# A change to a kernel

A Trainium2 kernel in raw Bass. Each change is traced through the code before it is run; then its result is given, and at the end why.

## The inputs

From the reference program:

~~~python
D_MODEL = 1024
BATCH = 1
SEQ = 1024
DEPTH = 1
PLE_DIM = 256
EPS = 1e-6
HG_HEADS = 4
HG_DK = 128
HG_DV = 128
HG_WIDTH = HG_HEADS * HG_DK
HG_CHUNK = 64
RET_HEADS = 4
RET_DK = 128
RET_DV = 256
RET_QK_WIDTH = RET_HEADS * RET_DK
RET_V_WIDTH = RET_HEADS * RET_DV
RET_CHUNK = 128
ROPE_BASE = 10000.0
IN_SPLITS = [HG_WIDTH, HG_WIDTH, HG_WIDTH, HG_WIDTH,
             RET_QK_WIDTH, RET_QK_WIDTH, RET_V_WIDTH, RET_V_WIDTH,
             D_MODEL, D_MODEL]
IN_TOTAL = sum(IN_SPLITS)
N_GROUPS = 4
EXPERTS_PER_GROUP = 8
N_EXPERTS = N_GROUPS * EXPERTS_PER_GROUP
TOP_K_IN_GROUP = 2
D_EXPERT = 256
kernel_name = 'hybrid_hgrn2_retention_hmoe_block'
_drawn_inputs = setup_inputs
def setup_inputs(seed: int = 0) -> dict:
    key = jax.random.key(seed)
    ks = jax.random.split(key, 24)
    f32 = jnp.float32
    def nrm(k, shape, fan):
        return jax.random.normal(k, shape, f32) * (fan ** -0.5)
    def gain(k, shape):
        return 1.0 + 0.02 * jax.random.normal(k, shape, f32)
    return {
        'x': jax.random.normal(ks[0], (BATCH, SEQ, D_MODEL), f32),
        'p': jax.random.normal(ks[1], (DEPTH, BATCH, SEQ, PLE_DIM), f32),
        'mix_norm': gain(ks[2], (DEPTH, D_MODEL)),
        'w_in': nrm(ks[3], (DEPTH, D_MODEL, IN_TOTAL), D_MODEL),
        'hg_lb_logits': 0.5 * jax.random.normal(ks[4], (DEPTH + 1, HG_WIDTH), f32),
        'hg_norm': gain(ks[5], (DEPTH, HG_DV)),
        'ret_norm': gain(ks[6], (DEPTH, RET_DV)),
        'w_branch_a': nrm(ks[7], (DEPTH, HG_WIDTH, D_MODEL), HG_WIDTH),
        'w_branch_b': nrm(ks[8], (DEPTH, RET_V_WIDTH, D_MODEL), RET_V_WIDTH),
        'w_out': nrm(ks[9], (DEPTH, D_MODEL, D_MODEL), D_MODEL),
        'ffn_norm': gain(ks[10], (DEPTH, D_MODEL)),
        'w_router_group': nrm(ks[11], (DEPTH, D_MODEL, N_GROUPS), D_MODEL),
        'b_router_group': 0.01 * jax.random.normal(ks[12], (DEPTH, N_GROUPS), f32),
        'w_router_expert': nrm(ks[13], (DEPTH, D_MODEL, N_EXPERTS), D_MODEL),
        'b_router_expert': 0.01 * jax.random.normal(ks[14], (DEPTH, N_EXPERTS), f32),
        'w_expert_gate': nrm(ks[15], (DEPTH, N_EXPERTS, D_MODEL, D_EXPERT), D_MODEL),
        'w_expert_up': nrm(ks[16], (DEPTH, N_EXPERTS, D_MODEL, D_EXPERT), D_MODEL),
        'w_expert_down': nrm(ks[17], (DEPTH, N_EXPERTS, D_EXPERT, D_MODEL), D_EXPERT),
        'ple_norm': gain(ks[18], (DEPTH, D_MODEL)),
        'w_ple_gate': nrm(ks[19], (DEPTH, D_MODEL, D_MODEL), D_MODEL),
        'w_ple_proj': nrm(ks[20], (DEPTH, PLE_DIM, D_MODEL), PLE_DIM),
        'final_norm': gain(ks[21], (D_MODEL,)),
    }
def setup_inputs(seed=0):
    import zlib
    import numpy as np
    out = dict(_drawn_inputs(seed))
    spreads = {}
    factors = {'hg_norm': 10.97,
     'ret_norm': 11.892,
     'b_router_group': 6.343,
     'b_router_expert': 14.468,
     'ple_norm': 64.0,
     'final_norm': 7.563,
     'ffn_norm': 3.167}
    for name, (base, spread) in spreads.items():
        noise = np.random.default_rng([zlib.crc32(name.encode()), seed]).standard_normal(out[name].shape)
        drawn = base * np.exp(spread * noise) if base else spread * noise
        out[name] = __import__('jax').numpy.asarray(drawn.astype(out[name].dtype))
    for name, factor in factors.items():
        out[name] = (out[name] * factor).astype(out[name].dtype)
    return out
~~~

## The kernel

This version passes the check below. Parts that the changes do not touch are left out, as marked.

~~~python
from contextlib import ExitStack
import numpy as np
import concourse.bass as bass
import concourse.mybir as mybir
F32 = mybir.dt.float32
F32R = mybir.dt.float32r
F16 = mybir.dt.float16
I32 = mybir.dt.int32
ALU = mybir.AluOpType
ACT = mybir.ActivationFunctionType
AX = mybir.AxisListType
P = 128
S = 1024
D = 1024
KT = D // P
TT = S // P
HALF = 512
# ... lines 18 to 36 left out
GROUPS, PER_GROUP = 4, 8
EXPERTS = GROUPS * PER_GROUP
DE = 256
# ... lines 40 to 45 left out
CHUNK = 2048
# ... lines 47 to 56 left out
    def __init__(self, eng, sem, base=0):
        self.eng, self.sem, self.base, self.n = eng, sem, base, 0
# ... lines 59 to 62 left out
    def wait(self, n=None):
# ... lines 64 to 74 left out
def at(i, n):
    return isinstance(i, int) and i == n
# ... lines 77 to 100 left out
    def sem(self, name):
        self.sems.append(self.nc.alloc_semaphore(f"{self.stage}_{name}"))
        return self.sems[-1]
# ... lines 104 to 110 left out
        mm = nc.tensor.matmul(out, sl, mh, start=False, stop=(k == n - 1))
# ... lines 112 to 143 left out
def normalised_values(nc, dram, kept):
# ... lines 145 to 151 left out
    LATE, EARLY_ROWS = slice(S // 2, S), slice(0, S // 2)
    PARTS = ("T4", "T1", "S1", "S4", "B22", "S2", "T2", "S3", "T3")
    PRODUCTS = ("A12.B21", "A11.B11", "A22.T4", "S1.T1", "S4.B22", "S2.T2", "S3.T3")
# ... lines 155 to 161 left out
    with Memory(nc, "vals") as m:
        values, hT_hi, hT_lo, ident = kept["values"], kept["hT_hi"], kept["hT_lo"], kept["ident"]
# ... lines 164 to 186 left out
        w_hi_ok, w_lo_ok, full = m.sem("w_hi_ok"), m.sem("w_lo_ok"), m.sem("full")
        stored = [m.sem("stored_act"), m.sem("stored_dve")]
        copies_in = {name: m.sem(f"{name}_in") for name in ("B11", "B21", "B12", "B22")}
# ... lines 190 to 214 left out
        rows_of = {"B11": (3, 0), "B21": (1, 2)}
        s1_raw = values[:, HK:KT, HG_W + W:VW]
        raws = {"T4": [in_rows(t) for t in rows_of["B21"]], "T1": [in_rows(t) for t in rows_of["B11"]],
# ... lines 218 to 227 left out
        LEFT, RIGHT = slice(0, HK), slice(HK, KT)
        plain = {"A11": (LEFT, LATE), "A12": (RIGHT, LATE), "A21": (LEFT, EARLY_ROWS), "A22": (RIGHT, EARLY_ROWS)}
        def operand(name):
            if name in plain:
                return hT_hi[:, plain[name][0], plain[name][1]], hT_lo[:, plain[name][0], plain[name][1]]
            if name == "B11":
# ... lines 234 to 244 left out
        def done_at(product, place=3):
            return TT + 4 * PRODUCTS.index(product) + place + 1
        def out_of(name, j):
            row, col = {"C11": (HK, 0), "C12": (HK, W), "C21": (0, 0), "C22": (0, W)}[name]
            return values[:, row + j, HG_W + col:HG_W + col + W]
        def chain(j):
            return spread[:, j, :]
        def quarter(n):
            return slice(n * KQ, (n + 1) * KQ)
        def half_of(half):
            return slice(4 * half, 4 * half + 4)
# ... lines 256 to 265 left out
        def store_before(eng, g):
            if g >= 4:
                eng.wait_ge(stored[g % 2], (g - 4) // 2 + 1)
        kept["vals_full"], kept["vals_done"] = full, done_at("S3.T3")
        kept["vals_stored"] = stored[1]
        @block.sync
        def _(sp):
# ... lines 273 to 276 left out
            def load_first(n):
                cols = slice(0, AHEAD_T * P)
                sp.dma_start(raw[:, quarter(n), cols], xT_rows[:, quarter(n), cols]).then_inc(first_in[n], 16)
            def load_xT(t):
                cols = slice(t * P, (t + 1) * P)
# ... lines 282 to 287 left out
            def load_rows(name, first_k):
                for h, t in enumerate(rows_of[name]):
                    sp.wait_ge(summed, row_of(t))
                    ks = slice(first_k + 2 * h, first_k + 2 * h + 2)
                    sp.dma_start(in_rows(t), w_rows[:, ks, RV:RV + W]).then_inc(copies_in[name], 16)
            def load_area(name, area, first_k):
                sp.wait_ge(full, AHEAD_T)
                for h in range(2):
                    ks = slice(first_k + 2 * h, first_k + 2 * h + 2)
# ... lines 297 to 310 left out
            sp.dma_start(ident[:], dram["ident"]).then_inc(ident_in, 16)
# ... lines 312 to 326 left out
            load_rows("B11", 0)
            load_area("B22", b22_raw, HK)
            load_rows("B21", HK)
            sp.wait_ge(full, done_at("S1.T1"))
# ... lines 331 to 333 left out
        def _(act):
            def weights(n):
                act.wait_ge(w_in[n], 32)
                act.wait_ge(full, AHEAD_T)
                nc.scalar.copy(w_hi[:, 1, quarter(n), :], w_raw[:, 1, quarter(n), :]).then_inc(w_hi_ok, 1)
            def part_high(name, summed_at=None, room=0):
                if room:
                    act.wait_ge(full, room)
# ... lines 342 to 345 left out
            def keep(name, product, j):
                act.wait_ge(full, done_at(product, j))
                nc.scalar.copy(out_of(name, j), sums[:, j, :]).then_inc(stored[0], 1)
# ... lines 349 to 368 left out
            def store(t):
                act.wait_ge(full, t + 1)
                out, src = values[:, t, 0:W], sums[:, t % 4, :]
                if t < AHEAD_T:
                    act.wait_ge(rstd_ok, row_of(t))
                    nc.scalar.activation(out, src, ACT.Copy, scale=stat[:, 3, t:t + 1]).then_inc(stored[0], 1)
                    return
                nc.scalar.copy(out, src).then_inc(stored[0], 1)
# ... lines 377 to 410 left out
            keep("C11", "A12.B21", 0)
            high(2)
            for j in range(1, 4):
                keep("C11", "A12.B21", j)
# ... lines 415 to 420 left out
            part_high("S4", "S4 half {} step 1", done_at("A11.B11"))
            act.wait_ge(copies_in["B22"], 32)
            part_high("B22", None, done_at("A22.T4"))
            for j in range(4):
                keep("C22", "S1.T1", j)
            part_high("S2", "S2 half {} step 1", done_at("S1.T1"))
# ... lines 427 to 429 left out
            part_high("S3", "S3 half {} step 2", done_at("S4.B22"))
# ... lines 431 to 436 left out
        def _(dve):
# ... lines 438 to 442 left out
            def part_low(name, room=0):
                if room:
                    dve.wait_ge(full, room)
# ... lines 446 to 460 left out
            def weight_sums():
                dve.wait_ge(copies_in["B12"], 32)
                dve.wait_ge(copies_in["B11"], 32)
# ... lines 464 to 467 left out
                dve.wait_ge(full, TT)
# ... lines 469 to 475 left out
            def second_sums():
                dve.wait_ge(full, done_at("A11.B11"))
                for h in range(2):
                    V.tensor_tensor(raws["S2"][h], raws["S1"][h], half_of_plain(hT_hi, "A11", h),
                                    ALU.subtract).then_inc(sum_ok, 1)
                for h in range(2):
                    dve.wait_ge(sum_ok, sum_at(f"S2 half {h} step 0"))
                    V.tensor_tensor(raws["S2"][h], raws["S2"][h], half_of_plain(hT_lo, "A11", h),
# ... lines 484 to 497 left out
            def third_sums():
                dve.wait_ge(full, done_at("S1.T1"))
                for h in range(2):
                    V.tensor_tensor(raws["S3"][h], half_of_plain(hT_hi, "A11", h), half_of_plain(hT_hi, "A21", h),
                                    ALU.subtract).then_inc(sum_ok, 1)
                for n, (name, op) in enumerate((("A11", ALU.add), ("A21", ALU.subtract))):
# ... lines 504 to 507 left out
            def join(name, src, j):
                V.tensor_tensor(out_of(name, j), src, out_of(name, j), ALU.add).then_inc(stored[1], 1)
# ... lines 510 to 524 left out
            def diagonal(t):
# ... lines 526 to 531 left out
                V.tensor_scalar(diag[:, j % 2, :], ident[:], stat[:, 3, t:t + 1], None, ALU.mult).then_inc(diag_ok, 1)
# ... lines 533 to 549 left out
            def store(t):
                dve.wait_ge(full, t + 1)
                out, src = values[:, t, 0:W], sums[:, t % 4, :]
                if t < AHEAD_T:
                    dve.wait_ge(rstd_ok, row_of(t))
                    V.tensor_scalar(out, src, stat[:, 3, t:t + 1], None, ALU.mult).then_inc(stored[1], 1)
                    return
                V.tensor_copy(out, src).then_inc(stored[1], 1)
# ... lines 558 to 606 left out
            first_sum(1)
            low(1)
            scale(2)
            first_sum(2)
            low(2)
            weight_sums()
# ... lines 613 to 628 stand in the diff
            part_low("S3")
            part_low("T3")
            for place, j in enumerate(FOLLOWED):
                dve.wait_ge(full, done_at("S2.T2", place))
                dve.wait_ge(stored[0], 16 + j + 1)
                join("C12", chain(j), j)
# ... lines 635 to 638 left out
            for place, j in enumerate(FOLLOWED):
                dve.wait_ge(full, done_at("S3.T3", place))
                join("C21", chain(j), j)
                join("C22", chain(j), j)
        @block.tensor
        def _(pe):
# ... lines 645 to 655 left out
            def one_step(t, k):
# ... lines 657 to 663 left out
                if k == KT - 1:
                    mm.then_inc(full, 1)
# ... lines 666 to 681 left out
            def product(name, out, j, begin=True, spread_at=None):
                left, right = name.split(".")
                (ah, al), (bh, bl) = operand(left), operand(right)
                cols = slice(j * P, (j + 1) * P)
# ... lines 686 to 693 left out
                mm.then_inc(full, 1)
            def quarters():
# ... lines 696 to 701 left out
                for j in range(4):
                    product("A11.B11", chain(j), j)
                pe.wait_ge(part_lo_ok, part_at("T4", 1))
                for j in range(4):
                    pe.wait_ge(hT_lo_ok, scaled_at(j, 1))
                    pe.wait_ge(stored[0], 4 + j + 1)
                    product("A22.T4", sums[:, j, :], j)
                pe.wait_ge(part_lo_ok, part_at("S1", 1))
                for j in range(4):
                    pe.wait_ge(stored[0], 8 + j + 1)
                    product("S1.T1", sums[:, j, :], j)
                pe.wait_ge(part_lo_ok, part_at("B22", 1))
                for j in range(4):
                    pe.wait_ge(stored[0], 12 + j + 1)
                    product("S4.B22", sums[:, j, :], j, begin=False)
                pe.wait_ge(part_lo_ok, part_at("T2", 1))
                for j in FOLLOWED:
                    pe.wait_ge(stored[1], 4 + j + 1)
                    product("S2.T2", chain(j), j, begin=False)
                pe.wait_ge(part_lo_ok, part_at("T3", 1))
                for place, j in enumerate(FOLLOWED):
                    pe.wait_ge(stored[1], 8 + place + 1)
                    product("S3.T3", chain(j), j, begin=False)
                pe.wait_ge(stored[1], 12 + 4)
# ... lines 726 to 734 left out
def project_block(nc, pe, ring, kept, i, u, sums, per_done, halves=(0, 1)):
    pe.wait_ge(ring.lo_ok, 2 * i + u + 1)
    for half in halves:
        cols = slice(half * HALF, (half + 1) * HALF)
        mm = three_passes(nc, sums[:, half, :],
                          [(ring.hi[:, u, k, :], ring.lo[:, u, k, :], kept["hT_hi"][:, k, cols],
                            kept["hT_lo"][:, k, cols]) for k in range(KT)])
    if 1 in halves:
        mm.then_inc(per_done, 1)
def hgrn_heads(nc, dram, kept):
# ... lines 745 to 747 left out
    with Memory(nc, "hgrn") as m:
        raw, swapped, copied, swap_ok = kept["raw"], kept["swapped"], kept["copied"], kept["swap_ok"]
# ... lines 750 to 763 left out
        consts, bound_d, bound, zeroed = m.sem("consts"), m.sem("bound_d"), m.sem("bound"), m.sem("zeroed")
        projected, sig, f_ok, k_ok = m.sem("projected"), m.sem("sig"), m.sem("f_ok"), m.sem("k_ok")
        q_ok, q_scaled, total_ok, up = m.sem("q_ok"), m.sem("q_scaled_ok"), m.sem("total_ok"), m.sem("up")
        paired, masked = m.sem("paired"), m.sem("masked")
# ... lines 768 to 772 left out
        values, ident = kept["values"], kept["ident"]
# ... lines 774 to 795 left out
        def _(sp):
# ... lines 797 to 805 left out
            exchange_halves(sp, raw, swapped, copied, swap_ok, 0)
        @block.scalar
        def _(act):
# ... lines 809 to 832 left out
            def retention_copy(u):
                act.wait_ge(projected, 2 * HG_HEADS + u + 1)
                nc.scalar.copy(raw[:, 1 - u], sums[:, 1 - u].rearrange("p a b -> p (a b)")).then_inc(copied, 1)
# ... lines 836 to 862 left out
        def _(dve):
            dve.wait_ge(kept["vals_full"], kept["vals_done"])
            nc.vector.memset(scores[:], 0.0).then_inc(zeroed, 1)
            nc.vector.memset(state[:, 0, :], 0.0).then_inc(zeroed, 1)
            nc.vector.memset(lb[:, 3, :], 0.0).then_inc(zeroed, 1)
            dve.wait_ge(consts, 32)
            nc.vector.tensor_tensor(lb[:, 0, :], logits[:, 0, :], logits[:, 1, :], ALU.subtract).then_inc(bound_d, 1)
            dve.wait_ge(zeroed, 3)
# ... lines 871 to 885 left out
            def scale(i, n):
                h = 1 << (n - 1)
                of_lower, of_upper = even_odd(total(i, h))
                dve.wait_ge(paired, PAIRED * i + n + 1)
# ... lines 890 to 898 left out
            def mask(i, n):
                level = NL - n
                dve.wait_ge(paired, PAIRED * i + n + 1)
# ... lines 902 to 949 left out
        def _(pe):
            def piece(i, u, n, steps=(0, 1, 2, 3)):
# ... lines 952 to 962 left out
                cols = slice(half * HALF, (half + 1) * HALF)
# ... lines 964 to 974 left out
            def pair(i, n):
# ... lines 976 to 990 left out
                mm.then_inc(paired, 1)
            def keys(i, half):
                if half == 0:
                    pe.wait_ge(up, UP * i + UP)
                for j in range(4):
                    t = 4 * half + j
                    mm = nc.tensor.transpose(turned[half][:, j, :], K[:, i % 2, t * P:(t + 1) * P], ident[:])
# ... lines 998 to 1031 left out
            pe.wait_ge(zeroed, 3)
# ... lines 1033 to 1057 left out
def exchange_halves(sp, raw, swapped, copied, swap_ok, i):
    H = P // 2
    sp.wait_ge(copied, 2 * i + 2)
    sp.dma_start(swapped[0:H], raw[H:P]).then_inc(swap_ok, 16)
    sp.dma_start(swapped[H:P], raw[0:H]).then_inc(swap_ok, 16)
def retention_heads(nc, dram, kept):
    NC = TT
    with Memory(nc, "reten") as m:
# ... lines 1066 to 1068 left out
        raw, swapped, copied, swap_ok = kept["raw"], kept["swapped"], kept["copied"], kept["swap_ok"]
# ... lines 1070 to 1084 left out
        consts, zeroed = m.sem("consts"), m.sem("zeroed")
# ... lines 1086 to 1090 left out
        paired, scored = m.sem("paired"), m.sem("scored")
# ... lines 1092 to 1097 left out
        values, ident = kept["values"], kept["ident"]
# ... lines 1099 to 1129 left out
        def _(sp):
# ... lines 1131 to 1136 left out
            def head(i):
                if i:
                    sp.wait_ge(rot_ok, 2 * i)
                    exchange_halves(sp, raw, swapped, copied, swap_ok, i)
# ... lines 1141 to 1155 left out
        def _(act):
            def copies(i, u):
# ... lines 1158 to 1160 left out
                nc.scalar.copy(raw[:, u, :], sums[:, u].rearrange("p a b -> p (a b)")).then_inc(copied, 1)
# ... lines 1162 to 1210 left out
        def _(dve):
            to = Steps(dve, T_sum)
            dve.wait_ge(kept["hgrn_out_ok"], 2 * HG_HEADS)
            nc.vector.memset(state[:, 0, :], 0.0).then_inc(zeroed, 1)
            dve.wait_ge(zeroed, 1)
            def by_cos(i):
                dve.wait_ge(copied, 2 * i + 2)
# ... lines 1218 to 1224 left out
            def head(i):
                def score(half):
                    dve.wait_ge(paired, 2 * i + half + 1)
# ... lines 1228 to 1249 left out
                def T_begin():
                    if i:
                        dve.wait_ge(T_out[0], 32 * i)
                    T_make(3, 0, (B12[0], B11[0], ALU.subtract), (B12[1], ALU.add), (B11[1], ALU.subtract))
# ... lines 1254 to 1269 left out
                B11, B12, B21, B22 = ([kept[name][:, 4 * k + i, r * HALF:(r + 1) * HALF].bitcast(F32)
# ... lines 1271 to 1294 left out
                if i + 1 == RET_HEADS:
                    dve.wait_ge(reduced, parts_before(RET_HEADS))
                    for cols, width in ((slice(0, HG_HEADS), HG_DV), (slice(HG_HEADS, HEADS - 1), RET_DV)):
# ... lines 1298 to 1328 left out
        def _(pe):
            def project(i, u, halves=(0, 1)):
                if 0 in halves:
                    pe.wait_ge(copied, 2 if i == 1 else 2 * i - 1 + u)
# ... lines 1333 to 1337 left out
            def head(i):
                def keys(half):
# ... lines 1340 to 1346 left out
                    for j in range(4):
                        mm = nc.tensor.transpose(keys_ps[:, j, :], chunk(rot[:, 1, :], 4 * half + j), ident[:])
                    mm.then_inc(k_turned, 1)
                def pair(half):
# ... lines 1351 to 1356 left out
                    mm.then_inc(paired, 1)
# ... lines 1358 to 1378 left out
                if i == 0:
                    project(1, 0)
                    project(1, 1, (0,))
                    pe.wait_ge(zeroed, 1)
# ... lines 1383 to 1403 left out
def gate_heads(nc, dram, kept):
    NJ = VW // P
    HG_BLOCKS = HG_W // P
    PLAIN, PARTS, SLOTS_W = 4, 7, 4
    GATED = (NJ - PLAIN) // 2
    COUPLES = GATED + KT
    with Memory(nc, "gate") as m:
        values, y_hi, y_lo, ident = kept["values"], kept["y_hi"], kept["y_lo"], kept["ident"]
        hT_hi, hT_lo = kept["hT_hi"], kept["hT_lo"]
        rstd, rstd_ok = kept["rstd"], kept["rstd_ok"]
        board = Board(nc, kept["start"])
# ... lines 1415 to 1473 left out
        def _(sp):
# ... lines 1475 to 1499 left out
            last = PARTS * (COUPLES - 1)
            sp.wait_ge(w_lo_ok, last + 6)
            sp.dma_start(ring.raw[:, 0, 0:4], dram["w_a"].rearrange("(k p) c -> p k c", p=P)[:, :, 0:P]).then_inc(merge_asked[0], 16)
            sp.wait_ge(w_lo_ok, last + 7)
            sp.dma_start(ring.raw[:, 1], dram["w_b"].rearrange("(k p) c -> p k c", p=P)[:, :, 0:P]).then_inc(merge_asked[1], 16)
        @block.scalar
        def _(act):
# ... lines 1507 to 1563 left out
            for p in range(COUPLES):
                last = p + 1 == COUPLES
# ... lines 1566 to 1571 left out
                if last:
# ... lines 1573 to 1576 left out
                if not last:
# ... lines 1578 to 1589 left out
                if not last:
# ... lines 1591 to 1593 left out
        def _(dve):
# ... lines 1595 to 1671 left out
            for p in range(COUPLES):
                last = p + 1 == COUPLES
# ... lines 1674 to 1685 left out
                if last:
# ... lines 1687 to 1691 left out
                if not last:
# ... lines 1693 to 1703 left out
                if not last:
# ... lines 1705 to 1709 left out
                if not last:
# ... lines 1711 to 1713 left out
        def _(pe):
            def turn(t):
# ... lines 1716 to 1718 left out
                for j in range(TT):
                    mm = nc.tensor.transpose(turned[:, t % 2, j, :], values[:, j, t * P:(t + 1) * P], ident[:])
# ... lines 1721 to 1755 left out
    def at(self, name, kib, shape, dt=F32):
        return self.nc.alloc_sbuf_tensor_at(f"two_{name}", shape, dt, offset=self.start + int(kib * 1024))
# ... lines 1758 to 1802 left out
def second_part(nc, dram, kept, out):
    KA, KB = HG_W // P, RET_V // P
    R = GROUPS + EXPERTS
# ... lines 1806 to 1808 left out
    last = KT - 1
    with Memory(nc, "two") as m:
        board = Board(nc, kept["start"])
        ident = kept["ident"]
        m.sb("room", [P, int(ROOM * 256)])
        banks = m.ps("banks", [P, 8, HALF])
# ... lines 1815 to 1820 left out
        multiplied, gated, merged_ok = (m.sem(n) for n in ("multiplied", "gated", "merged_ok"))
# ... lines 1822 to 1828 left out
        wo_parts = [(0, slice(0, KQ2)), (0, slice(KQ2, KT)), (HALF, slice(0, KT))]
# ... lines 1830 to 1840 left out
        whole = board.at("whole", 72, [P, 2, KT, P])
# ... lines 1842 to 1844 left out
        w_r = board.at("w_r", 144, [P, KT, R])
        bias = board.at("bias", 145.125, [P, R])
# ... lines 1847 to 1855 left out
        earlier = board.at("earlier", 150.9375, [P, P])
        best, empty = board.at("best", 207.0625, [P, 4]), board.at("empty", 207.09375, [P, E])
        onehot = board.at("onehot", 184, [P, 2, T, P], F16)
        logits = board.at("logits", 200, [P, T, R])
# ... lines 1860 to 1870 left out
        cnt_i, cnt_j, more = board.at("cnt_i", 204.75, [P, E], I32), board.at("cnt_j", 204.875, [P, E], I32), board.at("more", 205, [P, E])
        incl, excl = board.at("incl", 205.125, [P, E]), board.at("excl", 205.25, [P, E])
        g4s = board.at("g4s", 205.375, [P, T, G])
        stat = board.at("stat", 205.5, [P, 8, T])
        ple_gain = board.at("ple_gain", 205.75, [P, KT])
        consts, late_consts = m.sem("consts"), m.sem("late_consts")
# ... lines 1877 to 1882 stand in the diff
        slots_mm, slots_ok = m.sem("slots_mm"), m.sem("slots_ok")
        chunks = ExpertRing(nc, m, board)
        x = board.at("x", 0, [P, XS, D])
        xT_hi, xT_lo = zip(*((board.at(f"xT_hi{u}", 16 + 8 * u, [P, KT, P], F32R),
                              board.at(f"xT_lo{u}", 20 + 8 * u, [P, KT, P], F32R)) for u in range(2)))
        y = board.at("y", 32, [P, YS, D])
# ... lines 1889 to 1891 left out
        zeroed = m.sem("zeroed")
# ... lines 1893 to 1937 left out
        rows_in, stored = [m.sem(f"rows_in{u}") for u in range(2)], [m.sem(f"stored{u}") for u in range(2)]
# ... lines 1939 to 1944 left out
        LAST_PARTS = [(slice(0, HALF), 2), (slice(HALF, HALF + 256), 3), (slice(HALF + 256, D), 4)]
        marks = {}
# ... lines 1947 to 1973 left out
        def further(eng, n, before, body, after=None):
# ... lines 1975 to 1983 left out
        def _(dve):
# ... lines 1985 to 1993 left out
            def gated_by(c, n, half=None):
# ... lines 1995 to 1997 left out
                dve.wait_ge(multiplied, products(c, n, 1 if half is None else half))
# ... lines 1999 to 2021 left out
            for c in range(last):
                tile(c)
            wo_split(0, slice(0, KQ2), 1)
            gated_by(last, 0)
            def last_half(half):
                cols = slice(half * HALF, (half + 1) * HALF)
                gated_by(last, 1, half)
                dve.wait_ge(gated, 2 * last + 2 + half)
                V.tensor_tensor(sig[:, 0, cols], sig[:, 0, cols], sig[:, 1, cols], ALU.add).then_inc(merged_ok, 1)
                dve.wait_ge(last_hi_ok, half + 1)
                V.tensor_tensor(m_lo[:, last, cols], sig[:, 0, cols], m_hi[:, last, cols].bitcast(F32),
# ... lines 2033 to 2035 left out
            steps = Steps(dve, placed)
# ... lines 2037 to 2053 left out
            def logit(t):
                dve.wait_ge(routed, t + 1)
                dve.wait_ge(rstd_ok, t + 1)
                link(V.scalar_tensor_tensor(out=logits[:, t, :], in0=banks[:, 2, (t % 2) * 64:(t % 2) * 64 + R],
                                            scalar=stat[:, 4, t:t + 1], in1=bias[:], op0=ALU.mult, op1=ALU.add))
                marks["logit", t] = steps.n
# ... lines 2060 to 2066 left out
            def choose_group(a, b):
                n = b - a
                Lg = logits[:, a:b, 0:G]
                Le = logits[:, a:b, G:R].rearrange("p t (g n) -> p t g n", g=G)
# ... lines 2071 to 2074 left out
            def choose_experts(a, b):
# ... lines 2076 to 2087 left out
                marks["either", a] = steps.n
            def carry(a, b):
# ... lines 2090 to 2094 left out
                marks["since", a] = steps.n
# ... lines 2096 to 2101 left out
            def place_rows(a, b):
# ... lines 2103 to 2106 left out
                marks["onehot", a] = steps.n
            wo_split(1, slice(0, 2), 2)
            wo_split(1, slice(2, KQ2), 3)
# ... lines 2110 to 2112 left out
            V.tensor_tensor(w_r[:], w_r[:], bc(gain_col[:], 2, R), ALU.mult).then_inc(gained_r, 1)
# ... lines 2114 to 2116 left out
            for q in range(4, 8):
                evict(q)
                if q == 4:
                    wo_split(2, slice(0, 4), 4)
                if q == 5:
                    wo_split(2, slice(4, 8), 5)
# ... lines 2123 to 2126 left out
            def gained_row(t, half):
                cols = slice(half * HALF, (half + 1) * HALF)
# ... lines 2129 to 2132 left out
            for t in range(TT - 1):
# ... lines 2134 to 2139 left out
                if t == 4:
                    choose_experts(0, 4)
                    carry(1, 5)
                if t == 5:
                    place_ranks(0, 4, 1)
                    place_rows(0, 4)
# ... lines 2146 to 2152 stand in the diff
                    choose_group(4, 6)
            t = TT - 1
            gained_row(t, 0)
            evict(8 + t)
            gained_row(t, 1)
            def place_middle():
# ... lines 2159 to 2161 left out
            logit(t)
# ... lines 2163 to 2179 left out
            def first_x_lo():
                for half, (ready, done) in enumerate(((first_hi, first_lo), (xT_hi_ok, xT_lo_ok))):
                    dve.wait_ge(ready, 1)
                    ks = slice(4 * half, 4 * half + 4)
# ... lines 2184 to 2189 left out
            def weight_logits():
                link(V.tensor_tensor(g4s[:], logits[:, :, 0:G], bc(gmax[:], 2, G), ALU.subtract))
                link(V.tensor_tensor(den[:], m2[:], m1[:], ALU.subtract))
                marks["exps"] = steps.n
# ... lines 2194 to 2261 left out
            def over_place():
# ... lines 2263 to 2270 left out
                marks["owners"] = v.n
# ... lines 2272 to 2285 left out
                marks["over"] = v.n
# ... lines 2287 to 2307 left out
            def add_experts(t):
                u = t % 2
                if t == 0:
# ... lines 2311 to 2315 left out
                    for half in range(2):
                        cols = slice(half * HALF, (half + 1) * HALF)
# ... lines 2318 to 2326 left out
            def low(t):
                if t == 0:
                    for half in range(2):
                        dve.wait_ge(t_hi_ok, half + 1)
                        ks = slice(4 * half, 4 * half + 4)
# ... lines 2332 to 2342 left out
            def mix(t):
# ... lines 2344 to 2348 left out
                for half in range(2):
                    cols = slice(half * HALF, (half + 1) * HALF)
# ... lines 2351 to 2355 left out
            def last_mix():
                t, u = TT - 1, (TT - 1) % 2
                dve.wait_ge(early_back, LOADED + 16 * len(EARLY))
                dve.wait_ge(stored[u], 16 * (t // 2))
# ... lines 2360 to 2378 left out
            def back(t):
# ... lines 2380 to 2386 left out
                if t >= 2:
                    dve.wait_ge(stored[u], 16 * (t // 2))
# ... lines 2389 to 2412 left out
        def _(sp):
# ... lines 2414 to 2438 left out
            sp.wait_ge(multiplied, products(last, 1, 1))
# ... lines 2440 to 2444 left out
            with nc.allow_non_contiguous_dma("router weights have 4 and 32 columns"):
                sp.dma_start(gain_col[:], dram["ffn_norm_col"]).then_inc(late_consts, 16)
                sp.dma_start(w_r[:, :, 0:G], dram["w_rg"].rearrange("(k p) c -> p k c", p=P)).then_inc(late_consts, 16)
                sp.dma_start(w_r[:, :, G:R], dram["w_re"].rearrange("(k p) c -> p k c", p=P)).then_inc(late_consts, 16)
                sp.dma_start(bias[:, 0:G], dram["b_rg"].to_broadcast([P, G])).then_inc(late_consts, 16)
                sp.dma_start(bias[:, G:R], dram["b_re"].to_broadcast([P, E])).then_inc(late_consts, 16)
# ... lines 2451 to 2464 left out
            sp.wait_ge(routed, TT)
# ... lines 2466 to 2491 left out
            further(sp, more_tiles, lambda: sp.wait_ge(over_placed, marks["owners"]), spill, lambda: sp.wait_ge(results_ok, 1))
            scatter_waits(sp)
            for t in range(TT + 2):
# ... lines 2495 to 2506 left out
                if t >= 2:
                    v = t - 2
                    cols = slice(0, HALF if v == TT - 1 else D)
                    sp.wait_ge(res_ok, v + 1)
                    sp.dma_start(out[v * P:(v + 1) * P, cols], res[:, v % 2, cols]).then_inc(stored[v % 2], 16)
            for u in range(2):
                sp.wait_ge(stored[u], 16 * TT // 2)
            sp.wait_ge(last_stored, 16)
        @block.scalar
        def _(act):
# ... lines 2517 to 2519 left out
            def w_split(c, n):
                act.wait_ge(w_loaded[n], 16 * c + 16)
                if c >= 2 or (n and c):
                    act.wait_ge(multiplied, products(c - 1, 1, 1) if n else products(c - 2, 0, 1))
# ... lines 2524 to 2529 left out
            for c in range(last):
# ... lines 2531 to 2538 left out
            wo_split(0, slice(0, KQ2))
            def last_half(half):
                cols = slice(half * HALF, (half + 1) * HALF)
                act.wait_ge(merged_ok, last + half + 1)
                A.copy(m_hi[:, last, cols], sig[:, 0, cols]).then_inc(last_hi_ok, 1)
            last_half(0)
            last_half(1)
            for arrived, ks in ((wo_in[1], slice(0, 2)), (wo_later, slice(2, KQ2))):
# ... lines 2547 to 2549 left out
            for ks in (slice(0, 4), slice(4, 8)):
                wo_split(2, ks)
            def square(t, half):
# ... lines 2553 to 2555 left out
                cols = slice(half * HALF, (half + 1) * HALF)
                A.activation(sq[:, cols], x2[:, t, cols], ACT.Square, scale=D ** -0.5,
                             accum_out=stat[:, half, t:t + 1]).then_inc(summed, 1)
            def copy(t, part):
                act.wait_ge(turned_ok[part], t + 1)
                if t >= 2:
                    act.wait_ge(routed, t - 1)
                A.copy(whole[:, t % 2, 4 * part:4 * part + 4, :], banks[:, part, :].rearrange("p (k t) -> p k t", t=P)
                       ).then_inc(copied[part], 1)
            act.wait_ge(late_consts, 16 * 8)
            for t in range(TT):
                copy(t, 0)
                square(t, 0)
                square(t, 1)
# ... lines 2570 to 2575 stand in the diff
                act.wait_ge(row_ok, t + 1)
                act.dma_start(dram["rows"][t * P:(t + 1) * P, :], rows[:, t % 2, :]).then_inc(rows_out[t % 2], 16)
                if t == 1:
                    act.wait_ge(early_w_in, LOADED + 16)
                    A.copy(early_w_hi[:], early_w_raw[:]).then_inc(early_hi_ok, 1)
                if t == 2:
                    act.wait_ge(early_p_in, LOADED + 16)
# ... lines 2583 to 2613 left out
            act.wait_ge(placed, marks["exps"])
# ... lines 2615 to 2704 left out
            def gates(t):
                act.wait_ge(rstd3, t + 1)
                for half in range(2):
                    cols = slice(half * HALF, (half + 1) * HALF)
# ... lines 2709 to 2712 left out
            def second_square(t):
# ... lines 2714 to 2716 left out
                for half in range(2):
                    cols = slice(half * HALF, (half + 1) * HALF)
# ... lines 2719 to 2774 left out
        @block.gpsimd
        def _(pool):
            def gather(b, column, sem):
                pool.indirect_dma_start(x[:, b, :], None, dram["rows"], bass.IndirectOffsetOnAxis(ap=column, axis=0),
                                        bounds_check=S - 1, oob_is_err=False).then_inc(sem, 16)
            def scatter(b, column, sem, y=y):
                pool.indirect_dma_start(dram["results"], bass.IndirectOffsetOnAxis(ap=column, axis=0),
                                        y[:, b, :], None, bounds_check=PAIRS - 1, oob_is_err=False).then_inc(sem, 16)
            nc.gpsimd.memset(tok[:], FAR).then_inc(zeroed, 1)
            pool.wait_ge(out_full, 16)
            nc.gpsimd.memset(x[:], 0.0).then_inc(zeroed, 1)
            pool.wait_ge(zeroed, 2)
            pool.indirect_dma_start(g4s[:, 0:2, :].rearrange("p t g -> p (t g)"), None, dram["desc"],
                                    bass.IndirectOffsetOnAxis(ap=tok[:, 0:1], axis=0),
                                    bounds_check=P - 1, oob_is_err=False).then_inc(warmed, 16)
            for u in range(2):
                pool.wait_ge(rows_out[u], 16 * TT // 2)
            pool.wait_ge(slots_ok, 1)
# ... lines 2793 to 2817 left out
        def _(pe):
            def tile(c):
                for n, (j0, kt) in enumerate(((0, KA), (KA, KB))):
# ... lines 2821 to 2826 left out
                    for half in range(2):
# ... lines 2828 to 2836 left out
                        mm.then_inc(multiplied, 1)
            for c in range(KT):
                tile(c)
            def project(n, t, sums, between=None):
                first_k = wo_parts[n][1].start
                for k in range(first_k, wo_parts[n][1].stop):
# ... lines 2843 to 2848 left out
                    mm = nc.tensor.matmul(sums, lo, whi, start=False, stop=(k == last))
                return mm
            def last_columns(k):
                if k in (KQ2, KQ2 + 2):
                    pe.wait_ge(wo_lo_ok, 2 + (k - KQ2) // 2)
                if k == last:
                    pe.wait_ge(last_lo_ok, 1)
            pe.wait_ge(wo_lo_ok, 1)
            pe.wait_ge(gated, 2 * last)
            pe.wait_ge(m_lo_ok, last)
# ... lines 2859 to 2863 left out
            pe.wait_ge(gated, 2 * last + 3)
# ... lines 2865 to 2867 left out
            def turn(t, part):
                pe.wait_ge(evicted, 8 + t + 1 if part else t + 1)
                if t:
                    pe.wait_ge(copied[part], t)
                else:
                    pe.wait_ge(evicted, 5 + part)
                for k in range(4):
                    c = (4 * part + k) * P
                    mm = nc.tensor.transpose(banks[:, part, k * P:(k + 1) * P], x2[:, t, c:c + P], ident[:])
                mm.then_inc(turned_ok[part], 1)
            def router(t, part=None):
                if t and part != 1:
                    pe.wait_ge(placed, marks["logit", t - 1])
                for k in range(KT) if part is None else range(4 * part, 4 * part + 4):
                    if k % 4 == 0:
                        pe.wait_ge(copied[k // 4], t + 1)
                    mm = nc.tensor.matmul(banks[:, 2, (t % 2) * 64:(t % 2) * 64 + R], whole[:, t % 2, k, :], w_r[:, k, :],
# ... lines 2885 to 2890 stand in the diff
                if a:
                    pe.wait_ge(placed, marks["onehot", 0])
                for t in range(a, b):
                    tables = [(earlier_r, either[:, t, :])] + ([(ones_r, since[:, t, :])] if t else [])
                    for n, (w, src) in enumerate(tables):
                        mm = nc.tensor.matmul(banks[:, 3, t * E:(t + 1) * E], w[:], src, start=(n == 0), stop=(n == len(tables) - 1))
                mm.then_inc(ranked, 1)
            def last_ranks(part):
                if part == 0:
                    pe.wait_ge(placed, marks["since", 5])
# ... lines 2901 to 2904 left out
                pe.wait_ge(placed, marks["either", 6])
# ... lines 2906 to 2909 left out
            def slots(a, b):
                pe.wait_ge(placed, marks["onehot", a])
# ... lines 2912 to 2916 left out
            def early_half(n, half):
                cols = slice(half * HALF, (half + 1) * HALF)
                rows_ = slice(n * P, (n + 1) * P)
                if n == 0:
                    pe.wait_ge(copied[half], TT)
# ... lines 2922 to 2925 left out
                pe.wait_ge(early_kept, HALVES + 2)
                for _ in range(n):
                    nc.tensor.matmul(banks[:, 1, :], earlier_r[:], bc(earlier_r[:], 1, 4), start=True, stop=True)
            pe.wait_ge(wo_lo_ok, 5)
            pe.wait_ge(gained_r, 1)
            def before(t):
# ... lines 2932 to 2941 stand in the diff
                pe.wait_ge(evicted, 4 + t + 1 if t >= 4 else t + 1)
                project(2, t, banks[:, 4 + t % 4, :], between=before(t)).then_inc(out_full, 1)
                if t + 1 < TT:
                    turn(t + 1, 0)
            ranks(4, 6)
            router(TT - 1, 0)
            turn(TT - 1, 1)
            router(TT - 1, 1)
# ... lines 2950 to 2963 left out
            def turn_x(b, halfway=None):
                for k in range(KT):
                    mm = nc.tensor.transpose(banks[:, k // 4, (k % 4) * P:(k % 4 + 1) * P], x[:, b, k * P:(k + 1) * P], ident[:])
# ... lines 2967 to 2969 left out
            def gate_up(u, part, hi, lo):
                sums = banks[:, 2 + u, :]
                for j in range(KT // 2):
                    k = part * KT // 2 + j
                    cols = slice(j * 2 * DE, (j + 1) * 2 * DE)
                    nc.tensor.matmul(sums, xT_hi[u][:, k, :], hi[:, cols], start=(k == 0), stop=False)
                    nc.tensor.matmul(sums, xT_hi[u][:, k, :], lo[:, cols], start=False, stop=False)
                    mm = nc.tensor.matmul(sums, xT_lo[u][:, k, :], hi[:, cols], start=False, stop=(k == last))
                return mm
            def turn_h(u):
                for k in range(KD):
                    mm = nc.tensor.transpose(banks[:, 4, k * P:(k + 1) * P], silu[:, u, k * P:(k + 1) * P], ident[:])
                return mm
            def down(u, hi, lo, bank=5, halfway=None):
                for half in range(2):
                    parts = []
                    for k in range(KD):
                        cols = slice(k * D + half * HALF, k * D + (half + 1) * HALF)
# ... lines 2988 to 2992 left out
            def turn_expert(e):
# ... lines 2994 to 2996 left out
                else:
                    for part in range(2):
                        pe.wait_ge(copied[part], TT)
# ... lines 3000 to 3042 left out
            def over_slots():
                pe.wait_ge(over_placed, marks["over"])
# ... lines 3045 to 3064 left out
            def proj(t):
# ... lines 3066 to 3071 left out
                for half in range(2):
                    cols = slice(half * HALF, (half + 1) * HALF)
# ... lines 3074 to 3077 left out
            def turn_rows(t):
# ... lines 3079 to 3082 left out
                for k in range(KT):
# ... lines 3084 to 3087 left out
                    mm = nc.tensor.transpose(banks[:, k // 4, (k % 4) * P:(k % 4 + 1) * P], x2[:, t, k * P:(k + 1) * P], ident[:])
# ... lines 3089 to 3091 left out
            def gate_cols(t, cols, sums):
                u = t % 2
                for k in range(KT):
# ... lines 3095 to 3102 left out
                    mm = nc.tensor.matmul(sums, t_lo[:, u, k, :], f_hi[f][:, j, cols], start=False, stop=(k == last))
                mm.then_inc(gate_mm, 1)
            def gate_half(t, half):
                if t:
                    pe.wait_ge(gate_ok, 2 * t - 1 + half)
                gate_cols(t, slice(half * HALF, (half + 1) * HALF), banks[:, 2 + half, :])
# ... lines 3109 to 3124 left out
def shape_constants():
    f32 = np.float32
    c = {"ident": np.eye(P, dtype=f32)}
# ... lines 3128 to 3156 left out
def build(nc, dram, out):
# ... lines 3158 to 3164 left out
    with Memory(nc, "kept") as top:
        kept = {"ident": top.sb("ident", [P, P])}
        with Memory(nc, "mix") as mix:
# ... lines 3168 to 3183 left out
            kept["copied"], kept["swap_ok"] = mix.sem("copied"), mix.sem("swap_ok")
# ... lines 3185 to 3200 left out
def layout(x, p, mix_norm, w_in, hg_lb_logits, hg_norm, ret_norm, w_branch_a, w_branch_b, w_out,
# ... lines 3202 to 3205 left out
    def chunks(gate, up, down, finals):
        both = np.stack([gate, up], axis=2).reshape(EXPERTS, 2, KT // 2, P, 2 * DE).transpose(0, 1, 3, 2, 4)
        ends = down.reshape(EXPERTS, 1, DE // P, P, D).transpose(0, 1, 3, 2, 4)
        both, ends = both.reshape(EXPERTS, 2, P, CHUNK), ends.reshape(EXPERTS, 1, P, CHUNK)
        finals = [f.reshape(2, P, D).transpose(1, 0, 2).reshape(P, CHUNK) for f in finals]
        return np.concatenate([np.concatenate([both, ends], axis=1).reshape(CHUNKS * P, CHUNK), *finals])
# ... lines 3212 to 3235 left out
~~~

## The check

Each version is built for the chip and then run in the instruction-level simulator with its race detector on. The run must end, and the outputs must be finite and agree with the reference within bounds. A version can fail by a data race, a semaphore race, a deadlock, NaN or inf, wrong values, a read of memory that it has not written, or a refusal by the build. The simulator fills memory that was never written with NaN and refuses most reads of bytes that still belong to an earlier tile.

## Change 1, to the kernel above

~~~diff
--- before.py
+++ after.py
@@ -613,16 +613,16 @@
             part_low("T4", TT)
             first_sum_of_split(3)
             part_low("T1", done_at("A12.B21"))
-            for j in range(4):
-                dve.wait_ge(full, done_at("A11.B11", j))
-                dve.wait_ge(stored[0], 4 + j + 1)
-                join("C11", chain(j), j)
             part_low("S1")
             second_sums()
             fourth_sums()
             last_weight_sum()
             part_low("S4", done_at("A22.T4"))
             part_low("B22")
+            for j in range(4):
+                dve.wait_ge(full, done_at("A11.B11", j))
+                dve.wait_ge(stored[0], 4 + j + 1)
+                join("C11", chain(j), j)
             part_low("S2")
             part_low("T2")
             third_sums()
@@ -1877,6 +1877,9 @@
         gained_r = m.sem("gained_r")
         turned_ok, copied = ([m.sem(f"{n}{part}") for part in range(2)] for n in ("turned_ok", "copied"))
         routed = m.sem("routed")
+        paired, pair_copied = m.sem("paired"), m.sem("pair_copied")
+        logits_T = board.at("logits_T", 151.4375, [P, P])
+        PAIRS_END = 6
         summed, mean_ok, rooted, rstd_ok = m.sem("summed"), m.sem("mean_ok"), m.sem("rooted"), m.sem("rstd_ok")
         row_gained, row_ok, rows_out = m.sem("row_gained"), m.sem("row_ok"), [m.sem(f"rows_out{u}") for u in range(2)]
         placed, ranked, exps = m.sem("placed"), m.sem("ranked"), m.sem("exps")
@@ -2146,7 +2149,11 @@
                 if t == 6:
                     choose_experts(4, 6)
                     carry(5, 7)
-                logit(t)
+                if t % 2 and t < PAIRS_END:
+                    logit(t - 1)
+                    logit(t)
+                if t == PAIRS_END:
+                    logit(t)
                 if t == 3:
                     choose_group(0, 4)
                 if t == 5:
@@ -2570,6 +2577,11 @@
                 copy(t, 1)
                 act.wait_ge(mean_ok, t + 1)
                 A.activation(stat[:, 3, t:t + 1], stat[:, 2, t:t + 1], ACT.Sqrt).then_inc(rooted, 1)
+                if t % 2 and t < PAIRS_END:
+                    for u in range(2):
+                        act.wait_ge(paired, t + u)
+                        part = slice(64 * u, 64 * u + R)
+                        A.copy(logits_T[part, :], banks[part, 2, P:2 * P]).then_inc(pair_copied, 1)
                 act.wait_ge(rstd_ok, t + 1)
                 act.wait_ge(row_gained, 2 * t + 2)
                 A.activation(rows[:, t % 2, :], rows[:, t % 2, :], ACT.Copy, scale=stat[:, 4, t:t + 1]).then_inc(row_ok, 1)
@@ -2885,6 +2897,24 @@
                                           start=(k == 0), stop=(k == last))
                 if part != 0:
                     mm.then_inc(routed, 1)
+            def pair_router(t):
+                if t:
+                    pe.wait_ge(pair_copied, t)
+                for k in range(KT):
+                    if k % 4 == 0:
+                        pe.wait_ge(copied[k // 4], t + 2)
+                    for u in range(2):
+                        mm = nc.tensor.matmul(banks[64 * u:64 * u + R, 2, P:2 * P], w_r[:, k, :], whole[:, (t + u) % 2, k, :],
+                                              start=(k == 0), stop=(k == last))
+                        if k == last:
+                            mm.then_inc(paired, 1)
+            def turn_logits(t):
+                if t:
+                    pe.wait_ge(placed, marks["logit", t - 1])
+                for u in range(2):
+                    part = slice(64 * u, 64 * u + R)
+                    pe.wait_ge(pair_copied, t + u + 1)
+                    nc.tensor.transpose(banks[:, 2, part], logits_T[part, :], ident[part, part]).then_inc(routed, 1)
             def ranks(a, b):
                 pe.wait_ge(placed, marks["either", a])
                 pe.wait_ge(placed, marks["since", a + 1])
@@ -2932,10 +2962,14 @@
                 def between(k):
                     if t and k == 2:
                         turn(t - 1, 1)
-                    if t and k == 4:
-                        router(t - 1)
+                    if t in (2, 4, 6) and k == 4:
+                        pair_router(t - 2)
                         if t == 6:
                             ranks(0, 4)
+                    if t in (2, 4, 6) and k == 6:
+                        turn_logits(t - 2)
+                    if t == TT - 1 and k == 4:
+                        router(t - 1)
                 return between
             turn(0, 0)
             for t in range(TT):
~~~

### Trace

1. Hunks in order.
   - Hunk 1 moves the four C11 joins on the vector queue from before `part_low("S1")` to after `part_low("B22")`. It touches `chain(j)`, the C11 part of `values`, `full` and `stored`.
   - Hunk 2 adds semaphores `paired` and `pair_copied`, `logits_T` [P, P] F32 at 151.4375 KiB, and `PAIRS_END = 6`.
   - Hunk 3 makes `logit` run in pairs at t = 1, 3, 5, and singly at 6.
   - Hunk 4 adds scalar copies of bank 2, columns 128:256, into `logits_T`.
   - Hunk 5 adds `pair_router` (bank 2, columns 128:256) and `turn_logits` (bank 2, columns 0:36 and 64:100).
   - Hunk 6 calls them at t = 2, 4, 6 and leaves `router(6)` at t = 7.

2. Hunk 1, counts. `stored[1]` gets 4 increments from odd `store(t)`, then 5..8 from the C11 joins, then the C12 joins. The relative order of joins is unchanged. `S2.T2` accumulates onto `chain(j)` with `begin=False` after `pe.wait_ge(stored[1], 4 + j + 1)`, so the join still reads A11.B11 first.

3. Hunk 1, deadlock? The joins now sit behind `part_low("S4", done_at("A22.T4"))`. A22.T4 needs T4 low, `hT_lo_ok` and `stored[0]` 5..8. Those `stored[0]` counts come from the scalar `keep("C11", ...)`. No printed wait between there and S2.T2 needs `stored[1]`. No cycle shows.

4. Hunk 1, lost waits. The block also carried `full` >= done_at("A11.B11", 3), which came before `part_low("S1")`. `second_sums` has its own wait for A11.B11. `part_low("S1")` now follows only the A12.B21 wait of T1. Where the S1 low part lies is left out. The scalar queue's explicit A11.B11 room for S4 suggests that S4, not S1, takes the place freed by that product. Nothing printed shows a clash.

5. `logits_T`. It spans 151.4375 to 151.9375 KiB, just after `earlier` (150.9375 plus 0.5 KiB). Its neighbours in lines 1847-1870 are partly left out. Scalar writes partitions 0:36 and 64:100, and `logits_T[part, :]` reads exactly those. For the second pair, scalar waits `paired` >= 3. That increment follows the first pair's transposes on the tensor queue, whose matmuls complete in program order. The rewrite is ordered.

6. Operands of `pair_router`. Stationary is `w_r[:, k, :]` [128, 36], moving is [128, 128], and the output is [36, 128] at partitions 0 or 64, all F32. Does the second `start` wipe the first group? The Trainium skill's PSUM page gives a zero region of the bank times the quadrants written: 0-63 for u = 0 and 64-127 for u = 1. They are disjoint, so the interleaved groups survive. Columns 128:256 lie inside the 512-word bank.

7. Counts. `paired` becomes 1, 2 in the first pair, and scalar at t = 1 waits 1, 2; at t = 3 it waits 3, 4; at t = 5 it waits 5, 6. `pair_router(2)` waits `pair_copied` >= 2 and `copied` >= 4. `routed` rises by one per transpose, so copy(2) waits 1, copy(3) waits 2, copy(6) waits 5 and copy(7) waits 6. Rewriting `whole[:, t % 2]` therefore follows the matmuls that read it.

8. Deadlock in the new order? At t = 2 the tensor queue turns tile 1's second part at k = 2 (`evicted` >= 10), pairs at k = 4 and transposes at k = 6. Scalar copy(0) and copy(1) need no `routed`. Vector blocks at logit(0) in iteration 1 until k = 6, and the tensor queue needs nothing later from it. At t = 6, `ranks(0, 4)` at k = 4 waits for marks from vector iteration 4. Vector iteration 5 then takes the ranks before logit(4). `choose_group(4, 6)` follows logit(5), and logit(6) comes alone. No cycle is visible.

9. Transpose values. `ident[part, part]` is a diagonal 36 × 36 block and `logits_T[part, :]` starts on the same partition. The output [128, 36] at column 64u is what `logit(t)` reads at `(t % 2) * 64`. Values agree.

10. Bank 2 across engines, between pairs. Can `pair_router(2)` write bank 2 while vector reads logit(0) or logit(1)? It has no direct `placed` wait. `turn(3, 1)` at t = 4, k = 2 waits `evicted` >= 12. By the tail's pattern that is `evict(11)` in vector iteration 3, after iteration 1's logits on a FIFO engine. The exact place of that evict is left out. The order is plausible.

11. Bank 2 inside a pair, tensor against vector. The first transpose raises `routed` to t + 1. Vector then satisfies `dve.wait_ge(routed, t + 1)` and reads bank 2, all partitions, columns 0:36. The second transpose waits only for `pe.wait_ge(pair_copied, t + u + 1)`, a scalar count, and writes bank 2, all partitions, columns 64:100. Does `placed` separate them? `turn_logits` waits `marks["logit", t - 1]`, which belongs to the previous pair, and nothing at all for t = 0. So logit(0) and the second transpose are unordered on one bank and the same quadrants.

12. Do disjoint columns excuse that? The Trainium skill's PSUM page says a tensor write and a vector read on one bank × quadrant collide even at disjoint columns, with no arbitration. The old chain kept this rule: `router(t)` waits `marks["logit", t - 1]` although its columns alternate. `ranks` with a > 0 likewise waits for `marks["onehot", 0]`.

13. Bank 2 inside a pair, tensor against scalar. The transpose for u = 0 needs only `pair_copied` >= t + 1, the first copy. Scalar's second copy reads partitions 64:100 of bank 2, columns 128:256, while that transpose writes all 128 partitions of bank 2. Quadrants 2 and 3 are shared and no wait orders the two. Two k steps of projection lie between, which makes an actual overlap less likely but does not order it.

14. Two transposes against each other. u = 0 uses rows 0-63 of the array and u = 1 uses rows 64-127, and both write bank 2. The PSUM page says different row tiles may not access one bank at the same time, and that software must synchronise them. `pair_copied` does not wait for the first transpose. This is a third conflict of the same kind.

15. Weighing. Counts, values, operand shapes and the queue orders close. The unordered bank 2 accesses in `turn_logits` do not. Bytes are disjoint in each, so the failure depends on the check treating a shared bank as a conflict. A pass remains possible if only bytes or an actual overlap count. The forecast is a PSUM bank conflict at the first pair, between the u = 1 transpose and logit(0), or between the u = 0 transpose and scalar's second copy.

Verdict before the run: it fails with a data race (chance of passing: 36 in 100).

### Result

The version failed with a data race.

~~~text
PsumBankConflict: PSUM bank conflict (core 0): PE WRITE(two_banks) and the earlier Activation READ(two_banks) both use PSUM bank 2, partitions 64-95, and nothing orders them: the earlier instruction is Activation instruction #432 and engine PE is only synchronized with Activation instructions through #431.
Prior Instruction I-8836 : ACT TensorCopy wait:S[two_paired]>=2 out=[dt.float32@two_logits_T_7006_set+8192:[[128, 36], [1, 128]]] in=[dt.float32@two_banks_set+263296:[[4096, 36], [1, 128]]]  update:S[two_pair_copied]++1
Current Instruction I-11349 :  PE Matmult wait:S[two_pair_copied]>=1 out=[dt.float32@two_banks_set+1024:[[4096, 128], [1, 36]]] in=[dt.float32@kept_ident_set:[[128, 36], [1, 36]], dt.float32@two_logits_T_7006_set:[[128, 36], [1, 128]]] start_tensor_calc=True stop_tensor_calc=True is_transpose=True tile_size=(64, 128) tile_position=(0, 0)  update:S[two_routed]++1
~~~

## Trying a fix

Step 13: transpose I-11349 waits `two_pair_copied` >= 1, so Activation #432 (I-8836, bank 2, partitions 64-95) is unordered. Both copies must precede both transposes. Steps 11 and 14 need the second transpose after the first and before `logit(t)`; step 10's reuse gets a direct wait.

~~~diff
--- before.py
+++ after.py
@@ -2056,5 +2056,5 @@
                 V.reciprocal(stat[:, 4, t:t + 1], stat[:, 3, t:t + 1]).then_inc(rstd_ok, 1)
             def logit(t):
-                dve.wait_ge(routed, t + 1)
+                dve.wait_ge(routed, t + 2 - t % 2 if t < PAIRS_END else t + 1)
                 dve.wait_ge(rstd_ok, t + 1)
                 link(V.scalar_tensor_tensor(out=logits[:, t, :], in0=banks[:, 2, (t % 2) * 64:(t % 2) * 64 + R],
@@ -2901,4 +2901,5 @@
                 if t:
                     pe.wait_ge(pair_copied, t)
+                    pe.wait_ge(placed, marks["logit", t - 1])
                 for k in range(KT):
                     if k % 4 == 0:
@@ -2912,7 +2913,9 @@
                 if t:
                     pe.wait_ge(placed, marks["logit", t - 1])
+                pe.wait_ge(pair_copied, t + 2)
                 for u in range(2):
                     part = slice(64 * u, 64 * u + R)
-                    pe.wait_ge(pair_copied, t + u + 1)
+                    if u:
+                        pe.wait_ge(routed, t + 1)
                     nc.tensor.transpose(banks[:, 2, part], logits_T[part, :], ident[part, part]).then_inc(routed, 1)
             def ranks(a, b):
~~~

Both scalar copies now precede either transpose, the transposes run one after the other, and vector reads bank 2 only after both. The next pair waits for the previous logits. All new waits count increments already issued earlier or by `turn_logits` itself, so no cycle shows. The risk left is a fault later in the run: the bytes of `logits_T` against left-out neighbours, or a side effect of the moved joins. Chance of passing: 80 in 100.

The patched version passed the check.

The run confirms that the patched version passes the simulator's check; it was not run on a chip. The patch cures the fault. It gives up the first transpose beside the second copy, and `logit(t)` for even t beside the second transpose. The older `placed` wait left in `turn_logits` now repeats the one in `pair_router`. The added `routed` and `placed` waits were not tested alone, so the run does not show whether the check needs them.

## Why change 1 failed

The deciding rule is in the Trainium skill's PSUM page and in the message: two engines on one bank × quadrant must be ordered, whatever the columns. Before the change, the printed scalar copies of this loop read banks 0 and 1, and `router(t)` waited for the previous logits.

By the PSUM page a chip does not arbitrate: an actual overlap raises `PSUM_COLLISION` and can return wrong data. Whether these two would overlap in time is not run.

The trace in hindsight. The forecast was right: its second candidate is the printed pair, and step 13 decided it.

The result settles step 15's doubt: the check faults a shared bank and quadrant that nothing orders, though the columns differ. Step 11 (second transpose against logit(0)) and step 14 (two row tiles in one bank) name further conflicts that no message confirms; the patched version orders both. Steps 4, 5, 8 and 10 rested partly on left-out lines. For step 10 the patched version adds a direct wait on `marks["logit", t - 1]` in `pair_router`.

To carry over. When a change splits PSUM work into partition halves through one bank, check that each tensor write is ordered, before or after, against every other engine's reads and writes of that bank in all quadrants it writes, not just against the copy that feeds it; disjoint columns order nothing.
